# A change to a kernel

A Trainium2 kernel in Tile. Each change is traced through the code before it is run; then its result is given, and at the end why.

## The inputs

From the reference program:

~~~python
D_MODEL = 1024
BATCH = 1
SEQ = 1024
DEPTH = 2
GRID_W = 64
CTX_LEN = 256
EPS = 1e-6
GLA_HEADS = 4
GLA_DK = 32
GLA_DV = 64
GLA_K = GLA_HEADS * GLA_DK
GLA_V = GLA_HEADS * GLA_DV
GATE_RANK = 16
GATE_TEMP = 16.0
GLA_CHUNK = 64
DIFF_HEADS = 4
DIFF_DH = 64
DIFF_DV = 2 * DIFF_DH
DIFF_QK = DIFF_HEADS * 2 * DIFF_DH
DIFF_V = DIFF_HEADS * DIFF_DV
Q_BLOCK = 128
ROPE_BASE = 10000.0
AX_DIM = DIFF_DH // 2
POOL_WINDOWS = (2, 4, 8, 16)
POOL_CH = 64
POOL_W = len(POOL_WINDOWS) * POOL_CH
MIX_WIDTH = GLA_V + DIFF_V + POOL_W
IN_SIZES = (GLA_K, GLA_K, GLA_V, GLA_V, GATE_RANK, GATE_RANK, DIFF_QK, DIFF_QK, DIFF_V, POOL_W)
IN_COLS = GLA_K + GLA_K + GLA_V + GLA_V + GATE_RANK + GATE_RANK + DIFF_QK + DIFF_QK + DIFF_V + POOL_W
N_GROUPS = 4
EXPERTS_PER_GROUP = 4
N_EXPERTS = N_GROUPS * EXPERTS_PER_GROUP
TOP_K = 2
D_EXPERT = 512
MOE_BLOCK = 256
kernel_name = "hybrid_gla_diffattn_pool_hmoe_dit"
~~~

The reference program's inputs, by name, type and shape:

~~~text
x: float32 [1, 1024, 1024]
c: float32 [1, 1024]
ctx: float32 [1, 256, 1024]
c_ctx: float32 [1024]
w_mod: float32 [2, 1024, 6144]
b_mod: float32 [2, 6144]
norm1: float32 [2, 1024]
norm2: float32 [2, 1024]
w_in: float32 [2, 1024, 2592]
w_out: float32 [2, 1024, 1024]
gla_wa2_f: float32 [2, 16, 128]
gla_ba_f: float32 [2, 128]
gla_wa2_b: float32 [2, 16, 128]
gla_ba_b: float32 [2, 128]
gla_norm: float32 [2, 256]
lam_q1: float32 [2, 64]
lam_k1: float32 [2, 64]
lam_q2: float32 [2, 64]
lam_k2: float32 [2, 64]
diff_norm: float32 [2, 512]
pool_w: float32 [2, 4, 64, 64]
pool_scale: float32 [2, 256]
router_wg: float32 [2, 1024, 4]
router_bg: float32 [2, 4]
router_we: float32 [2, 1024, 16]
router_be: float32 [2, 16]
exp_w1: float32 [2, 16, 1024, 512]
exp_w3: float32 [2, 16, 1024, 512]
exp_w2: float32 [2, 16, 512, 1024]
final_norm: float32 [1024]
~~~

## The kernel

This version passes the check below. Parts that the changes do not touch are left out, as marked.

~~~python
import math
from contextlib import ExitStack
import concourse.bass as bass
import concourse.tile as tile
from concourse import mybir
from concourse._compat import with_exitstack
F32 = mybir.dt.float32
F32R = mybir.dt.float32r
BF16 = mybir.dt.bfloat16
I32 = mybir.dt.int32
AF = mybir.ActivationFunctionType
OP = mybir.AluOpType
# ... lines 13 to 15 left out
P = 128
D = 1024
KD = D // P
NCTX = 256
NLAT = 1024
NTOK = NCTX + NLAT
CT = NCTX // P
NTILE = NTOK // P
DEPTH = 2
# ... lines 25 to 27 left out
NG, EPG = 4, 4
NE = NG * EPG
DE = 512
NUNIT = 12
POOL_WINDOWS = (2, 4, 8, 16)
VGA = 304
N_TG = 14
G_QG, G_KG, G_OG, G_PL, G_KD, G_QD = 0, 1, 2, 4, 6, 10
# ... lines 36 to 41 stand in the diff
    return [(0, NCTX, 1), (NCTX, 512, 0), (NCTX + 512, 512, 0)]
@with_exitstack
def backbone_kernel(ctx: ExitStack, tc: tile.TileContext, x, ctx_in, cond, w_mod, b_mod, norm1, norm2, w_in_t, w_in_vg,
                    w_in_vd, w_out, wa2, gla_norm, lam_v, diff_norm, pool_w, pool_scale, router_w, router_b,
                    experts, final_norm, consts, rope, slot0, levels, edges, out, dbg=None, depth=DEPTH):
    nc = tc.nc
    dbg = dbg or {}
    def split(hi, lo, src):
        nc.scalar.activation(out=hi, in_=src, func=AF.Copy)
# ... lines 51 to 55 left out
    def rsqrt_seed(y, v):
        nc.vector.tensor_scalar(out=y.bitcast(I32), in0=v.bitcast(I32), scalar1=1, scalar2=None,
                                op0=OP.logical_shift_right)
        nc.vector.tensor_scalar(out=y.bitcast(I32), in0=y.bitcast(I32), scalar1=-1.0, scalar2=MAGIC,
                                op0=OP.mult, op1=OP.add)
    def rsqrt_step(y, t, v):
# ... lines 62 to 74 stand in the diff
    nc.sync.dma_start(out=cs, in_=consts)
    ident = cs[:, C_ID:C_ID + P]
    mask_d = [cs[:, C_MF:C_MF + P], cs[:, C_MB:C_MB + P]]
    u_d = [cs[:, C_UF:C_UF + 130], cs[:, C_UB:C_UB + 130]]
    blk1 = cs[:, C_BO:C_BO + 2]
    e16 = cs[:, C_E16:C_E16 + 16]
# ... lines 81 to 90 left out
    modd = dram.tile([DEPTH, 2, 6 * D], F32, name="modd")
# ... lines 92 to 107 left out
    NB = 3
    for l in range(depth):
# ... lines 110 to 112 left out
        tiles = list(range(t0, NTILE))
        cap = NTOK if not last else NLAT
        ns = NE * cap
        lst = ctx.enter_context(ExitStack())
        lp = lst.enter_context(tc.tile_pool(name=f"lp{l}", bufs=1))
        slots = dram.tile([ns, 3], F32, name=f"slots{l}")
        nc.scalar.dma_start(out=slots, in_=slot0[0:ns, :])
        cnt_i = lp.tile([P, NE], I32, name="cnt_i")
        ix = lp.tile([P, NB * NE], I32, name="ix")
        sw = lp.tile([P, NB * NE], F32, name="sw")
        yx = lp.tile([P, NB * NE], I32, name="yx")
# ... lines 124 to 127 left out
        di = lp.tile([P, NTILE, 2], I32, name="di")
# ... lines 129 to 139 left out
        with ExitStack() as st:
# ... lines 141 to 145 left out
            def load_raw(src, n):
                parts = 1 if n == P else 2
                raws = []
                for j in range(parts):
# ... lines 150 to 153 left out
                    raws.append(rv)
# ... lines 155 to 173 left out
            with ExitStack() as st1:
                sp = st1.enter_context(tc.tile_pool(name=f"s1{l}", bufs=2, reuse_waits="tile"))
# ... lines 176 to 180 left out
                def mod_round(lm, r):
# ... lines 182 to 185 left out
                    for k in range(KD):
# ... lines 187 to 193 left out
                        yield
# ... lines 195 to 200 left out
                    for g in range(4):
                        nc.scalar.dma_start(out=modd[lm, :, r * 2048 + g * 512:r * 2048 + (g + 1) * 512],
# ... lines 203 to 219 left out
                    yield
# ... lines 221 to 229 left out
                def front(ci):
                    ss = sp.tile([P, 2], F32, name="ss", tag="ss")
                    zf[ci] = hp.tile([P, 2, D], F32, name="zf", tag=f"hl{ci}", bufs=1)
                    for i in range(2):
                        sq = sp.tile([P, D], BF16, name="sq", tag="stg")
                        nc.scalar.activation(out=sq, in_=xf[ci][:, i, :], func=AF.Square, accum_out=ss[:, i:i + 1])
                    nc.vector.tensor_scalar(out=ss, in0=ss, scalar1=1.0 / D, scalar2=EPS, op0=OP.mult, op1=OP.add)
                    rs = rsqrt(sp, ss, [P, 2], "r2")
                    for i in range(2):
                        nc.vector.tensor_scalar(out=zf[ci][:, i, :], in0=xf[ci][:, i, :], scalar1=rs[:, i:i + 1], scalar2=None, op0=OP.mult)
                def turn(ci):
                    c = 1 if ci == 0 else 0
                    hh[ci] = hp.tile([P, KD, 256], F32R, name="hh", tag=f"hh{ci}", bufs=1)
                    for kp in range(KD // 2):
# ... lines 244 to 250 left out
                        for j in range(2):
                            k = 2 * kp + j
                            o = hf[:, k % 4, :]
                            if j == 0:
                                nc.scalar.activation(out=o, in_=tp[:, j, :], func=AF.Identity,
                                                     scale=mod_ab[:, l, c, 1, k:k + 1], bias=mod_ab[:, l, c, 0, k:k + 1])
# ... lines 257 to 259 left out
                        if kp % 2:
                            ks_ = slice(2 * kp - 2, 2 * kp + 2)
                            nc.scalar.activation(out=hh[ci][:, ks_, :], in_=hf, func=AF.Copy)
# ... lines 263 to 271 left out
                for i in range(2):
                    a = sp.tile([64, 256], F32, name=f"aT{i}", bufs=1)
                    nc.gpsimd.memset(a, 1.0)
                    aTs.append(a)
                w2 = sp.tile([64, 256], F32, name="w2", bufs=1)
                def vg_tile(ci, i):
                    t = 2 * ci + i
                    ps = mm_n(wv, VGA, t)
                    nc.scalar.activation(out=vg[:, t, :], in_=ps[:, 0:256], func=AF.Copy)
# ... lines 281 to 295 left out
                wt = [wp.tile([P, 2, KD, P], F32R, name="w", tag="w") for _ in range(2)]
# ... lines 297 to 300 left out
                if l == 0:
# ... lines 302 to 304 left out
                    for _ in mod_round(0, 0):
# ... lines 306 to 325 left out
                for p_, ci in enumerate(order):
# ... lines 327 to 329 left out
                    nc.scalar.activation(out=kT[:, off:off + 256], in_=ps[:, 0:256], func=AF.Copy)
# ... lines 331 to 333 left out
                    if aq:
                        za(*aq[0])
                        zq.append(aq.pop()[0])
                    if p_ + 2 < len(order):
                        front(order[p_ + 2])
                    if not (last and ci == 0):
                        ps = mm_t(wt[0], off, 256)
                        nc.scalar.activation(out=qT[:, off:off + 256], in_=ps[:, 0:256], func=AF.Copy, scale=GDK ** -0.5)
                    if zq:
                        zg(zq.pop())
                    if nx is not None:
# ... lines 345 to 348 left out
                    aq.append((ci, [vg_tile(ci, i) for i in range(2)]))
                mods = [(0, 1), (0, 2), (1, 0)] if l == 0 else [(1, 1), (1, 2)]
                def steps():
                    for a in mods:
                        yield from mod_round(*a)
                ms = steps()
                def ev_og(i):
                    def f(ps, off, n):
                        s = sp.tile([P, 512], F32, name="stg", tag="stg")
                        nc.scalar.activation(out=s[:, :n], in_=ps[:, :n], func=AF.Silu)
                        nc.scalar.dma_start(out=sgs[i, :, off:off + n], in_=s[:, :n])
# ... lines 360 to 363 left out
                def vd_batch(j, w, t):
                    ps = mm_n(w, 256, t)
                    s = sp.tile([P, 512], F32, name="vst", tag="stg")[:, 0:256]
                    nc.scalar.activation(out=s, in_=ps[:, 0:256], func=AF.Copy)
# ... lines 368 to 376 left out
                for ui, u in enumerate(seq):
# ... lines 378 to 386 left out
                    for bi, b in enumerate(bs):
                        b()
                        if aq:
                            za(*aq[0])
                            zq.append(aq.pop()[0])
# ... lines 392 to 396 left out
                        next(ms, None)
                    if ui == 2:
                        nc.scalar.activation(out=la, in_=la, func=AF.Exp, scale=-1.0)
                        nc.scalar.activation(out=la, in_=la, func=AF.Ln, bias=1.0)
                        nc.vector.tensor_tensor(out=la, in0=zm, in1=la, op=OP.subtract)
                for _ in ms:
# ... lines 403 to 414 left out
            wflag = gw.tile([1, 1], I32, name="wflag", bufs=1)
# ... lines 416 to 420 left out
            nc.sync.dma_start(out=gsq[:, 0, 0:4 * DHD], in_=lam_v[l:l + 1, :].to_broadcast([P, 4 * DHD]))
# ... lines 422 to 433 left out
            fw = list(range(NTILE))
            bw = list(range(CT - 1, -1, -1)) + list(range(NTILE - 1, CT - 1, -1))
# ... lines 436 to 442 left out
            def gla_decay(i):
# ... lines 444 to 451 left out
                nc.scalar.activation(out=ek, in_=cc[:, :, 0:P], func=AF.Exp, scale=-1.0)
# ... lines 453 to 468 left out
            def gla_att(i):
# ... lines 470 to 475 left out
                if i < NTILE - 1:
# ... lines 477 to 480 left out
                    nc.scalar.activation(out=g["kn"], in_=kps, func=AF.Copy)
                for d in aps:
                    am = gw.tile([P, GH, P], F32, name="am", tag=f"am{d}", bufs=1)
                    nc.vector.tensor_tensor(out=am, in0=aps[d], in1=mask_d[d].rearrange("p (o t) -> p o t", o=1).to_broadcast([P, GH, P]),
                                            op=OP.mult)
                    g["am", d] = am
            def gla_out(i):
# ... lines 488 to 490 left out
                for d, t in enumerate(slot_t[i]):
# ... lines 492 to 494 left out
                    for pr in range(2):
                        for s in range(1 if spi is None else 2):
                            for q in range(2):
                                h = 2 * pr + q
                                nc.tensor.matmul(ops[64 * q:64 * q + 64, pr, :],
                                                 lhsT=(vg[:, t, 64 * h:64 * h + 64], None if spi is None else spi[:, d, 64 * h:64 * h + 64])[s],
                                                 rhs=(g["am", d], qe[d][i % 2])[s][:, h, :], start=(s == 0), stop=(s == 1 or spi is None),
                                                 tile_position=(0, 64 * q))
                    if t not in seen:
                        seen.add(t)
                        nc.scalar.activation(out=oT[:, :, tsl(t)], in_=ops, func=AF.Copy)
                    else:
                        nc.vector.tensor_tensor(out=oT[:, :, tsl(t)], in0=oT[:, :, tsl(t)], in1=ops, op=OP.add)
                if i < NTILE - 1:
# ... lines 509 to 511 left out
                    if spi is None:
# ... lines 513 to 558 left out
            def gla_general():
                nq = [0]
                for d in range(2):
                    ue = gw.tile([P, 2, 130], F32, name="ue", tag="cc", bufs=1)[:, :, 0:P]
                    nc.sync.dma_start(out=ue, in_=edges[d])
                    st_ = None
                    for i, t in enumerate((fw, bw)[d]):
# ... lines 566 to 610 left out
                        if i < NTILE - 1:
# ... lines 612 to 626 left out
                            st_ = sn
# ... lines 628 to 647 left out
                def f(ps, off, n):
                    s = stg()
                    nc.scalar.activation(out=s[:, :n], in_=ps[:, :n], func=AF.Copy)
                    nc.gpsimd.dma_start(out=dst[:, off:off + n], in_=s[:, :n])
# ... lines 652 to 654 left out
                def f(ps, off, n):
                    s = stg()
                    m = max(0, NCTX - off)
                    if m:
                        nc.scalar.activation(out=s[:, :m], in_=ps[:, :m], func=AF.Copy, scale=sc)
                    if n > m:
                        o = off + m - NCTX
                        cos, sin = rp[:, 0, o:o + n - m], rp[:, 1, o:o + n - m]
                        sw = gw.tile([P, 512], F32, name="sw", tag="sw", bufs=1)[:, 0:n - m]
                        pv, sv = ps[:, m:n], s[:, m:n]
                        nc.vector.stream_shuffle(sw, pv, [(i + 16) % 32 for i in range(32)])
                        nc.vector.scalar_tensor_tensor(out=sv, in0=pv, scalar=sc, in1=cos, op0=OP.mult, op1=OP.mult)
                        nc.vector.scalar_tensor_tensor(out=sw, in0=sw, scalar=sc, in1=sin, op0=OP.mult, op1=OP.mult)
                        nc.vector.tensor_tensor(out=sv, in0=sv, in1=sw, op=OP.add)
                    shl = gw.tile([P, 2, 512], F32R, name="shl", tag="shl")
                    split(shl[:, 0, :n], shl[:, 1, :n], s[:, :n])
                    late.append(lambda: nc.scalar.dma_start(out=dst[:, :, off:off + n].rearrange("a p n -> p a n"),
                                                            in_=shl[:, :, :n].bitcast(F32)))
# ... lines 673 to 679 left out
            done = 0
            npc = len(pieces)
            for ui, (g, ev, lat) in enumerate(seq):
# ... lines 683 to 686 left out
                for bi, (off, n) in enumerate(cl):
# ... lines 688 to 691 left out
                    while pieces and (npc - len(pieces)) * (nb - 512) < done * npc:
# ... lines 693 to 706 left out
        def hbuf(nm, i):
            return wop.tile([P, 2, NTOK], F32R, name=nm, tag=f"{nm}{i}")
        qlz, kks, qhs = [], [], []
        for i in range(2):
            for arr, nm in ((qlz, "ql"), (kks, "kk"), (qhs, "qh")):
                arr.append(hbuf(nm, i))
        qsl = slice(t0 * P, NTOK)
        def head_load(h):
# ... lines 715 to 719 left out
            for kp, qp in parts:
                if kp is not None:
# ... lines 722 to 734 left out
        with ExitStack() as st:
            ap_ = ast.enter_context(tc.tile_pool(name=f"at{l}", bufs=1, reuse_waits="tile"))
            wk = ast.enter_context(tc.tile_pool(name=f"aw{l}", bufs=2, reuse_waits="tile"))
# ... lines 738 to 740 left out
            nt = len(tiles)
# ... lines 742 to 745 left out
            def pool_ops():
# ... lines 747 to 769 left out
                def scale(i, so, n):
# ... lines 771 to 774 left out
                def mat(i, off, n):
# ... lines 776 to 778 left out
                    nc.scalar.activation(out=mix[:, 6 + i, off:off + n], in_=ps[:, :n], func=AF.Copy, scale=psc[:, i:i + 1])
                for i in range(2):
                    pools.append(lambda i=i: load(i))
                    cur = pt_
                    for j in range(2 * i + 2):
                        done = j - 2 * i
                        if done < 0:
                            dsts = [(0, P, sums[j % 2])]
                        elif done == 0:
# ... lines 788 to 790 left out
                        for p0, p1, dst in dsts:
                            pools.append(lambda dst=dst, cur=cur, p0=p0, p1=p1, j=j: add(dst, cur, p0, p1, j))
                        cur = sums[j % 2]
                    pools.append(lambda i=i: edges(i))
                    for so, do, n in seqs:
                        pools.append(lambda i=i, so=so, n=n: (scale(i, so, n), sub(so, n)))
                    for off, n, c in chunks_of(l):
                        if not (last and c):
                            pools.append(lambda i=i, off=off, n=n: mat(i, off, n))
# ... lines 800 to 816 left out
            def expo(u, m):
# ... lines 818 to 822 left out
                nc.scalar.activation(out=pe[:, :nk], in_=u["S", m], func=AF.Exp, bias=u["mx", m], scale=1.0, accum_out=acc)
# ... lines 824 to 842 left out
            def evac(u, j0):
                if ("tp", j0) in u:
                    tp = u["tp", j0]
                    nc.scalar.activation(out=u["aT"][:, j0 * P:j0 * P + tp.shape[-1]], in_=tp, func=AF.Copy)
# ... lines 847 to 851 left out
            def norm_ops(h, oh):
                sqt = wk.tile([P, NTOK], F32, name="osq", tag="osq", bufs=1)
                var = wk.tile([P, nt], F32, name="ovar", tag="ovar", bufs=1)
                yv = wk.tile([P, nt], F32, name="ory", tag="ory", bufs=1)
                tv = wk.tile([P, nt], F32, name="ort", tag="ort", bufs=1)
                def a():
                    nc.gpsimd.tensor_tensor(out=sqt[:, qsl], in0=oh[:, qsl], in1=oh[:, qsl], op=OP.mult)
                def b():
                    vps = pS.tile([P, 512], F32, name="vps", tag="pb", bufs=1)
                    for t in tiles:
# ... lines 862 to 866 left out
                    rsqrt_seed(yv, var)
                def c():
                    rsqrt_step(yv, tv, var)
                def d(off, n):
                    bps = pS.tile([P, 512], F32, name="obp", tag="pb", bufs=1).rearrange("p (a b) -> p a b", a=4)
                    for i in range(n // P):
                        c0 = off // P + i - t0
                        nc.tensor.matmul(bps[:, i, :], lhsT=yv[:, c0:c0 + 1].to_broadcast([P, P]), rhs=ident)
# ... lines 875 to 887 left out
            def wslot(k, q):
# ... lines 889 to 892 left out
                else:
                    nm = ("ql0", "kk0", "qh0", "ql1", "kk1", "qh1")[q - 2]
                    wks[k] = wop.tile([P, 2, NTOK], F32R, name="wk" + nm, tag=nm)[:, :, 0:D]
# ... lines 896 to 903 left out
            def wsplit(j, eng):
                wslot(KO[j], j)
                w = wks[KO[j]]
                nc.scalar.activation(out=w[:, 0, :], in_=wraw[j], func=AF.Copy)
                eng.tensor_tensor(out=w[:, 1, :], in0=wraw[j], in1=w[:, 0, :].bitcast(F32), op=OP.subtract)
            t0r = tiles[0] * P
# ... lines 910 to 920 left out
            def wout_step(i):
                r = i - (len(order) - nt)
# ... lines 923 to 942 left out
            units = []
            todo = []
            ohs = {}
            seq_t = tiles
            order = [(h, t) for h in range(DH) for t in seq_t]
            for i in range(len(order) + 3):
                cur = None
                if i < len(order):
# ... lines 951 to 957 left out
                    units.append(cur)
                p1, p2, p3 = [units[i - j] if j <= i < len(order) + j else None for j in (1, 2, 3)]
# ... lines 960 to 962 left out
                for _ in range(len(todo) if i == len(order) else min(1, len(todo)) if i < len(order) else 0):
# ... lines 964 to 990 left out
                if p3:
                    nc.scalar.activation(out=p3["oh"][:, p3["t"] * P:(p3["t"] + 1) * P], in_=pb[:, 0:P], func=AF.Copy)
# ... lines 993 to 1012 left out
            wk = st.enter_context(tc.tile_pool(name=f"ow{l}", bufs=2, reuse_waits="tile"))
            bc = {}
            xts = {}
            def x_in(i):
                if i >= nt:
                    return
                r0 = tiles[i] * P
# ... lines 1020 to 1027 left out
            for c in ((0,) if last else (1, 0)):
                for nm, off in (("g1", 2 * D), ("sc2", 4 * D), ("sh2", 3 * D)):
                    bc[nm, c] = op1.tile([P, D], F32, name=f"{nm}{c}")
# ... lines 1031 to 1033 left out
            tot = op1.tile([P, NE], F32, name="tot")
            capb = op1.tile([P, NE], F32, name="capb")
# ... lines 1036 to 1039 left out
            for ci, c in enumerate((0,) if last else (1, 0)):
                for nm, off in (("g1", 2 * D), ("sc2", 4 * D), ("sh2", 3 * D)):
                    nc.sync.dma_start(out=bc[nm, c], in_=modd[l, c:c + 1, off:off + D].to_broadcast([P, D]))
                    if ci == 0 and nm == "g1":
                        x_in(0)
                if ci == 0:
                    nc.sync.dma_start(out=wrt, in_=router_w[l])
                    nc.sync.dma_start(out=cbr, in_=router_b[l:l + 1, :].rearrange("o (u n) -> o u n", u=1).to_broadcast([P, 2, 20]))
# ... lines 1048 to 1058 left out
            def tl(nm, shape, n, dt=F32):
                bufs = 3 if nm in ("eg", "wt", "rk", "rbs", "rm", "hot", "eb") else 2 if nm in ("rr", "rw") else 1
                if not n:
                    return wk.tile([P] + shape, dt, name=nm, tag=nm, bufs=bufs)
                return wk.tile([P, 3] + shape[1:], dt, name=nm, tag=nm, bufs=bufs)[:, 0:n]
            def bcx(v, shape):
                return v.to_broadcast([P] + shape)
            def route_a(ts):
                n = len(ts)
                a, b = ts[0], ts[0] + n
                L = lg[:, a:b, 0:4]
                E = lg[:, a:b, 4:20]
                r4b = r4.rearrange("p (o f) -> p o f", o=1).to_broadcast([P, n, 4])
                def first_hot(vals, mx, nm, o):
                    q = tl(nm, [n, 4], n)
# ... lines 1074 to 1079 left out
                    k = tl(nm + "k", [n, 1], n)
# ... lines 1081 to 1087 left out
                ogx = og.rearrange("p t (g o) -> p t g o", o=1).to_broadcast([P, n, 4, 4])
# ... lines 1089 to 1100 left out
                hot = tl("hot", [n, 2, NE], n)
                for j in range(n):
                    nc.vector.tensor_tensor(out=hot[:, j].rearrange("p z (g e) -> p z g e", g=4),
                                            in0=og[:, j, :].rearrange("p (z g e) -> p z g e", z=1, e=1).to_broadcast([P, 2, 4, 4]),
                                            in1=o12[:, j].rearrange("p z (g e) -> p z g e", g=1).to_broadcast([P, 2, 4, 4]), op=OP.mult)
                eb = tl("eb", [n, NE], n, BF16)
# ... lines 1107 to 1114 left out
            def route_mm(ts):
                n, hot, eb, eg, wt = T[ts[0]]
                rp_ = small[:, 32:32 + 2 * n * NE].rearrange("p (a t e) -> p a t e", a=2, e=NE)
                nc.tensor.matmul(rp_[:, 0], lhsT=ltb, rhs=eb)
                nc.tensor.matmul(rp_[:, 1], lhsT=onesb, rhs=eb)
                T[ts[0]] += (rp_,)
            def route_b(ts):
                n, hot, eb, eg, wt, rp_ = T[ts[0]]
                a, b = ts[0], ts[0] + n
                sv = sva[:, a:b]
                rk = tl("rk", [n, NE], n)
                q = tl("rq", [n, 2, NE], n)
                r_ = tl("rj", [n, 2, 1], n)
                lt = tl("rlt", [n, 2, 4], n)
                rm = tl("rm", [n, 2, 1], n)
# ... lines 1130 to 1152 stand in the diff
                t = ts[j]
                R = tl("rr", [2, P], 0)
                nc.vector.tensor_tensor(out=R, in0=it.rearrange("p (o q) -> p o q", o=1).to_broadcast([P, 2, P]),
                                  in1=bcx(rm[:, j], [2, P]), op=OP.is_equal)
                hb = tl("rh", [2, NB * NE], 0)
                eng.tensor_tensor(out=hb.rearrange("p z (b e) -> p z b e", b=NB),
                                  in0=bs[:, j].rearrange("p z (b e) -> p z b e", e=1).to_broadcast([P, 2, NB, NE]),
                                  in1=hot[:, j].rearrange("p z (b e) -> p z b e", b=1).to_broadcast([P, 2, NB, NE]), op=OP.mult)
                rhs = tl("rw", [2, 4, NB * NE], 0)
                eng.tensor_tensor(out=rhs, in0=hb.rearrange("p z (v q) -> p z v q", v=1).to_broadcast([P, 2, 4, NB * NE]),
                                  in1=sva[:, t].rearrange("p z (v q) -> p z v q", q=1).to_broadcast([P, 2, 4, NB * NE]), op=OP.mult)
                T["t", t] = (R, rhs)
            def route_s(t):
                R, rhs = T["t", t]
                for z in range(2):
                    nc.tensor.matmul(slp, lhsT=R[:, z, :], rhs=rhs[:, z], start=(t == tiles[0] and z == 0), stop=(t == tiles[-1] and z == 1))
            def route_c(ts):
                n, hot, rk = T[ts[0]][0], T[ts[0]][1], T[ts[0]][6]
                q = tl("sq_", [n, 2, NE], n)
                for j in range(n):
                    nc.gpsimd.tensor_tensor(out=rk[:, j, :], in0=rk[:, j, :], in1=capb, op=OP.add)
                    nc.gpsimd.tensor_tensor(out=q[:, j], in0=hot[:, j], in1=rk[:, j:j + 1, :].to_broadcast([P, 2, NE]), op=OP.mult)
                w = NE // 2
                while w:
                    nc.gpsimd.tensor_tensor(out=q[:, :, :, 0:w], in0=q[:, :, :, 0:w], in1=q[:, :, :, w:2 * w], op=OP.add)
                    w //= 2
# ... lines 1179 to 1185 stand in the diff
                            route_t(ts, j, eng)
# ... lines 1187 to 1194 stand in the diff
                if n == 0:
                    tms[i] = wk.tile([P, D], F32, name="tm3", tag="tm3")
                    sss[i] = wk.tile([P, 2], F32, name="ss3", tag="ss3")
                tm, xt, ss = tms[i], xts[i], sss[i]
                nc.vector.tensor_tensor(out=tm[:, ns_], in0=yp, in1=bc["g1", c][:, ns_], op=OP.mult)
                nc.vector.tensor_tensor(out=xt[:, ns_], in0=xt[:, ns_], in1=tm[:, ns_], op=OP.add)
                nc.vector.tensor_tensor(out=tm[:, ns_], in0=xt[:, ns_], in1=bc["sc2", c][:, ns_], op=OP.mult)
                sq = wk.tile([P, 512], BF16, name="sq3", tag="sq3")
# ... lines 1203 to 1220 stand in the diff
                if j == 0:
                    hts[i] = wk.tile([P, KD, P], F32, name="h2T", tag="h2T")
                tp = tpt[j]
                for q in range(4):
                    k = 4 * j + q
                    nc.tensor.transpose(tp[:, q, :], tms[i][:, k * P:(k + 1) * P], ident)
                nc.scalar.activation(out=hts[i][:, 4 * j:4 * j + 4, :], in_=tp, func=AF.Copy)
            def logits(i):
                c = 1 if tiles[i] < CT else 0
                for k in range(KD):
                    nc.tensor.matmul(small[:, 0:20], lhsT=hts[i][:, k, :], rhs=wrt[:, k, :], start=(k == 0), stop=(k == KD - 1))
                nc.vector.scalar_tensor_tensor(out=lg[:, tiles[i], :], in0=small[:, 0:20], scalar=sss[i], in1=cbr[:, c, :],
                                               op0=OP.mult, op1=OP.add)
            def mix_in(i):
                if i >= nt:
# ... lines 1236 to 1238 left out
                r0 = tiles[i] * P
                nc.scalar.activation(out=mh, in_=mix[:, :, r0:r0 + P], func=AF.Copy)
# ... lines 1241 to 1250 left out
            fin(0)
# ... lines 1252 to 1256 left out
            slp = py.tile([P, 4, NB * NE], F32, name="slp")
            batches = {j[-1]: tiles[j[0]:j[-1] + 1] for j in [(0, 2), (3, 5)] + ([(6, 6), (7, 7)] if last else [(6, 7), (8, 8), (9, 9)])}
            pend = []
            def slot():
                if pend:
                    pend.pop(0)()
            for i in range(1, nt + 1):
                if i < nt:
# ... lines 1265 to 1270 left out
                if i == 1:
                    for c in ((0,) if last else (1, 0)):
                        o = small[:, 200 + 32 * c:220 + 32 * c]
                        for k in range(KD):
                            nc.tensor.matmul(o, lhsT=mod_sh[:, l, c, k:k + 1].to_broadcast([P, P]), rhs=wrt[:, k, :],
                                             start=(k == 0), stop=(k == KD - 1))
                        nc.vector.tensor_tensor(out=cbr[:, c, :], in0=o, in1=cbr[:, c, :], op=OP.add)
                if i < nt:
                    slot()
                    proj(i, 0, range(4, KD))
                logits(i - 1)
# ... lines 1282 to 1291 stand in the diff
                    slot()
# ... lines 1293 to 1312 stand in the diff
            nc.sync.dma_start(out=dbg["xb"], in_=xb[P:])
            nc.sync.dma_start(out=dbg["h2"], in_=h2s)
        with ExitStack() as st:
            wk = st.enter_context(tc.tile_pool(name=f"mw{l}", bufs=2, reuse_waits="tile"))
            mp1 = st.enter_context(tc.tile_pool(name=f"m1{l}", bufs=1, reuse_waits="tile"))
            pm_ = st.enter_context(tc.tile_pool(name=f"pm{l}", bufs=1, space=PSUM))
            RAW = 8
            g2b = {}
            for c in ((0,) if last else (0, 1)):
                g2b[c] = mp1.tile([P, D], F32, name=f"g2{c}")
            swc = mp1.tile([P, NB * NE], F32, name="swc")
            eo = [EPG * g + i for i in range(EPG) for g in (0, 2, 1, 3)]
            seq = [(e, u) for e in eo for u in range(NUNIT)]
            raws = []
            def fetch():
                if seq:
                    e, u = seq.pop(0)
                    raw = wk.tile([P, D], F32, name="eraw", tag="eraw", bufs=RAW)
                    nc.sync.dma_start(out=raw, in_=experts[l, e, u])
                    raws.append(raw)
            def load_unit(u, more=True):
                raw = raws.pop(0)
                w = wk.tile([P, 2, D], F32R, name="ew", tag="ew", bufs=13)
                nc.scalar.activation(out=w[:, 0, :], in_=raw, func=AF.Copy)
                eng = nc.gpsimd if u % 3 == 2 else nc.vector
                eng.tensor_tensor(out=w[:, 1, :], in0=raw, in1=w[:, 0, :].bitcast(F32), op=OP.subtract)
                if more:
                    fetch()
                return w
# ... lines 1342 to 1357 stand in the diff
                def half(j, tag="xtp"):
                    tp = pm_.tile([P, 4, P], F32, name="xtp", tag=tag, bufs=1 if tag == "xtp" else 2)
                    for i in range(4):
                        nc.tensor.transpose(tp[:, i, :], g[:, (4 * j + i) * P:(4 * j + i + 1) * P], ident)
                    split(xh[:, 4 * j:4 * j + 4, :], xl[:, 4 * j:4 * j + 4, :], tp)
                    nc.vector.tensor_copy(out=xt[0][:, 4 * j:4 * j + 4, 0:P // 2], in_=xl[:, 4 * j:4 * j + 4, 0:P // 2].bitcast(F32))
                return half
            def gain(n, w, wc):
                yt = wk.tile([P, D], F32, name="yt", tag="yt")
                if not last:
                    nc.scalar.activation(out=yt[0:n], in_=g2b[1][0:n], func=AF.Copy, scale=wc[0:n])
                    nc.vector.scalar_tensor_tensor(out=yt[0:n], in0=g2b[0][0:n], scalar=w[0:n], in1=yt[0:n], op0=OP.mult, op1=OP.add)
                return yt
            def scatter(yt, y, n, w, yidx):
                if last:
                    nc.vector.scalar_tensor_tensor(out=yt[0:n], in0=y[0:n], scalar=w[0:n], in1=g2b[0][0:n], op0=OP.mult, op1=OP.mult)
# ... lines 1374 to 1377 left out
            def block(xt, units, wl_, wc_, yidx, side, s):
                xh, xl = xt[0][:, :, P // 2:], xt[1]
                gts = []
                def gtr(g, hf):
# ... lines 1382 to 1387 left out
                    gts.append((gh, gl))
                gs = []
                for hf in range(2):
                    hps = pm_.tile([P, 4, P], F32, name="hps", tag="hps" + s, bufs=2).rearrange("p a b -> p (a b)")
                    for u in range(4):
                        w = units[4 * hf + u]
                        for i in range(2):
                            k = 2 * u + i
                            mm3(hps, xh[:, k, :], xl[:, k, :], w[:, 0, i * 512:(i + 1) * 512], w[:, 1, i * 512:(i + 1) * 512],
                                k == 0, k == KD - 1)
                        if u == 3:
                            g = wk.tile([P, 256], F32, name="g", tag=f"g{s}2", bufs=1)
                            nc.scalar.activation(out=g, in_=hps[:, 0:256], func=AF.Silu)
                            nc.vector.tensor_tensor(out=g, in0=g, in1=hps[:, 256:512], op=OP.mult)
                            gs.append(g)
# ... lines 1403 to 1406 left out
                for f in range(4):
                    gh, gl = gts[f // 2]
                    w = units[8 + f]
# ... lines 1410 to 1419 left out
            def block_half(xt, units, wl_, wc_, yidx):
# ... lines 1421 to 1436 left out
                for hf, q0, n in ((0, 0, 2), (1, 0, 1), (1, 1, 1)):
                    w_ = n * P
                    hps = pm_.tile([P, 2, w_], F32, name="hps", tag="hpse", bufs=2)
                    for k in range(KD):
                        wu = units[4 * hf + k // 2][:, :, (k % 2) * 512:(k % 2 + 1) * 512].rearrange("p a (w q) -> p a w q", w=2)
                        wu = wu[:, :, :, q0 * P:q0 * P + w_]
                        pass2(hps, xw[:, k, 0:P], xw[:, k, R:P], wu[:, 0], wu[:, 1], k == 0, k == KD - 1)
# ... lines 1444 to 1447 left out
                    nc.scalar.activation(out=sv, in_=hps[R:], func=AF.Copy)
                    nc.vector.tensor_tensor(out=sv, in0=hps[0:R], in1=sv, op=OP.add)
                    nc.scalar.activation(out=g, in_=sv[:, 0], func=AF.Silu)
                    nc.vector.tensor_tensor(out=g, in0=g, in1=sv[:, 1], op=OP.mult)
                    gs.append((g, 2 * hf + q0, n))
                yps = pm_.tile([P, 2, 512], F32, name="yps", tag="yps", bufs=1)
                for f in range(4):
                    for n in range(2):
                        ns_ = slice(n * 512, (n + 1) * 512)
                        w = units[8 + f]
# ... lines 1458 to 1461 left out
                for n in range(2):
                    ns_ = slice(n * 512, (n + 1) * 512)
                    nc.scalar.activation(out=s[0:R, ns_], in_=yps[R:, n, :], func=AF.Copy)
                    nc.vector.tensor_tensor(out=s[0:R, ns_], in0=yps[0:R, n, :], in1=s[0:R, ns_], op=OP.add)
                scatter(yt, s, R, wl_, yidx)
            def col(e, b):
# ... lines 1468 to 1479 stand in the diff
                nc.vector.tensor_tensor(out=sw, in0=sw, in1=swc, op=OP.subtract)
            cnt = nc.values_load(cnt_i[0:1, eo[0]:eo[0] + 1], min_val=0, max_val=cap)
            gg[0] = gather(ix[:, col(eo[1], 0)], "xg0")
            gg[1] = gather(ix[:, col(eo[1], 1)], "xg1")
            for ei, e in enumerate(eo):
                x0, x1, x2 = xt_[ei % 2], xt_[2], xt_[(ei + 1) % 2]
                with tc.If(cnt > P + P // 2) as big:
                    g2 = gather(ix[:, col(e, 2)], "yt")
                    p2 = prep(g2, x2)
# ... lines 1489 to 1491 left out
                    block(x1, units, sw[:, col(e, 1)], swc[:, col(e, 1)], yx[:, col(e, 1)], side1, "e")
                    with tc.If(cnt > 2 * P + P // 2) as big2:
                        block(x2, units, sw[:, col(e, 2)], swc[:, col(e, 2)], yx[:, col(e, 2)], idle, "e")
                        with tc.If(cnt > 3 * P):
                            for t in tiles:
# ... lines 1497 to 1500 left out
                            with tc.For_i(e * cap + 3 * P, e * cap + cnt, P) as i:
                                sd = wk.tile([P, 3], F32, name="sd", tag="sd", bufs=1)
                                nc.sync.dma_start(out=sd, in_=slots[bass.ds(i, P), :])
                                si = wk.tile([P, 2], I32, name="si", tag="si", bufs=1)
                                nc.vector.tensor_copy(out=si, in_=sd[:, 0:2])
                                p3 = prep(gather(si[:, 0:1], "yt"), x1)
# ... lines 1507 to 1512 left out
                                block(x1, units, sd[:, 2:3], sd[:, 1:2], si[:, 1:2], idle, "e")
                    with big2.Else():
                        with tc.If(cnt > 2 * P):
                            block_half(x2, units, sw[:, col(e, 2)], swc[:, col(e, 2)], yx[:, col(e, 2)])
                with big.Else():
                    with tc.If(cnt > P):
                        block_half(x1, units, sw[:, col(e, 1)], swc[:, col(e, 1)], yx[:, col(e, 1)])
                nxt = []
                nx = {}
                def side(u):
                    if ei + 1 == NE:
                        return
                    f = eo[ei + 1]
                    nxt.append(load_unit(u))
# ... lines 1527 to 1529 left out
                    if u in (4, 8):
                        nx["p"] = prep(gg[j], (x2, x1)[j])
                    if u in (4, 6, 8, 10):
                        nx["p"](u // 2 % 2)
                    if u in (6, 10) and ei + 2 < NE:
                        gg[j] = gather(ix[:, col(eo[ei + 2], j)], f"xg{j}")
                block(x0, units, sw[:, col(e, 0)], swc[:, col(e, 0)], yx[:, col(e, 0)], side, "")
                if ei + 1 < NE:
                    units, cnt = nxt, nx["c"]
# ... lines 1539 to 1541 left out
        with ExitStack() as st:
            op1 = st.enter_context(tc.tile_pool(name=f"cb{l}", bufs=1))
            wk = st.enter_context(tc.tile_pool(name=f"cw{l}", bufs=3))
            fn = op1.tile([P, D], F32, name="fn")
            nc.scalar.dma_start(out=fn, in_=final_norm.to_broadcast([P, D]))
            for t in tiles:
# ... lines 1548 to 1551 left out
                ss = wk.tile([P, 1], F32, name="ss4", tag="ss4")
                nc.scalar.activation(out=sq, in_=xt, func=AF.Square, accum_out=ss)
                nc.vector.tensor_scalar(out=ss, in0=ss, scalar1=1.0 / D, scalar2=EPS, op0=OP.mult, op1=OP.add)
                rs = rsqrt(wk, ss, [P, 1], "r4")
# ... lines 1556 to 1563 left out
def layout(i):
# ... lines 1565 to 1599 left out
    ex = np.empty((DEPTH, NE, NUNIT, P, D), np.float32)
    for src, o in ((i["exp_w1"], 0), (i["exp_w3"], 256)):
        v = src.reshape(DEPTH, NE, 4, 2, P, 2, 256).transpose(0, 1, 5, 2, 4, 3, 6)
        ex[:, :, 0:8].reshape(DEPTH, NE, 2, 4, P, 2, 512)[..., o:o + 256] = v
    ex[:, :, 8:12] = i["exp_w2"].reshape(DEPTH, NE, 4, P, D)
# ... lines 1605 to 1608 left out
def constants():
# ... lines 1610 to 1642 left out
    s0 = np.zeros((NE * NTOK, 3), np.float32)
    s0[:, 1] = np.arange(NE * NTOK) % P
# ... lines 1645 to 1664 left out
def kernel(**inputs):
# ... lines 1666 to 1668 left out
    from concourse import mybir as _mybir
    from concourse.bass_utils import run_bass_kernel_spmd as _run
# ... lines 1671 to 1673 left out
    for name in _ORDER:
        arrays[f"in_{name}_dram"] = given[name]
        args.append(nc.dram_tensor(f"in_{name}_dram", given[name].shape, _mybir.dt.from_np(given[name].dtype),
                                   kind="ExternalInput").ap())
    args.append(nc.dram_tensor("out_0_dram", (NLAT, D), _mybir.dt.float32, kind="ExternalOutput").ap())
# ... lines 1679 to 1682 left out
~~~

## The check

Each version is built for the chip and then run in the instruction-level simulator with its race detector on. The run must end, and the outputs must be finite and agree with the reference within bounds. A version can fail by a data race, a semaphore race, a deadlock, NaN or inf, wrong values, a read of memory that it has not written, or a refusal by the build. The simulator fills memory that was never written with NaN and refuses most reads of bytes that still belong to an earlier tile. Tile gives a tile its slot at its first write; tiles of one tag take their slots in the order in which the code first writes them, while other ready work may be reordered; a deadlock over slots is found when the kernel is built. The race detector takes semaphore waits and drains, with what follows from them, as order. Queue order serves between TensorE's matmuls and transposes, except in the row-tile case below; on another engine it does not order a compute instruction's write after an earlier compute instruction's read, whatever the distance. It also counts as data races, when nothing orders them, two engines on one PSUM bank and 32-partition quadrant, reads included; two matmuls from different row tiles of one tiling mode into one bank and quadrant; and two Pool instructions in which different Q7 cores both read or both write the same 16 partitions, the cores being counted from each operand's start partition. A wait on an engine's compute instruction covers its earlier compute instructions. Most reads of SBUF or PSUM bytes last written under another tensor's name are refused, padding included.

## Change 1, to the kernel above

~~~diff
--- before.py
+++ after.py
@@ -36,6 +36,7 @@
 C_ID, C_MF, C_MB, C_UF, C_UB, C_LT, C_BO = 0, 128, 256, 384, 514, 644, 772
 C_E16, C_R4, C_PR, C_IW, C_END = 774, 790, 794, 858, 860
 MAGIC = 1597463007.0
+STOP = object()
 GLA_CLIP = 33.0
 GLA_RANGE = math.exp(-32.0)
 def chunks_of(layer):
@@ -62,13 +63,28 @@
         nc.vector.tensor_tensor(out=t, in0=y, in1=y, op=OP.mult)
         nc.vector.scalar_tensor_tensor(out=t, in0=t, scalar=-0.5, in1=v, op0=OP.mult, op1=OP.mult)
         nc.vector.scalar_tensor_tensor(out=y, in0=t, scalar=1.5, in1=y, op0=OP.add, op1=OP.mult)
+    def rsqrt_ops(y, t, v):
+        nc.vector.tensor_scalar(out=y.bitcast(I32), in0=v.bitcast(I32), scalar1=1, scalar2=None,
+                                op0=OP.logical_shift_right)
+        yield
+        nc.vector.tensor_scalar(out=y.bitcast(I32), in0=y.bitcast(I32), scalar1=-1.0, scalar2=MAGIC,
+                                op0=OP.mult, op1=OP.add)
+        for _ in range(3):
+            yield
+            nc.vector.tensor_tensor(out=t, in0=y, in1=y, op=OP.mult)
+            yield
+            nc.vector.scalar_tensor_tensor(out=t, in0=t, scalar=-0.5, in1=v, op0=OP.mult, op1=OP.mult)
+            yield
+            nc.vector.scalar_tensor_tensor(out=y, in0=t, scalar=1.5, in1=y, op0=OP.add, op1=OP.mult)
     def rsqrt(pool, v, shape, name):
         y = pool.tile(shape, F32, name=name + "y", tag=name + "y")
         t = pool.tile(shape, F32, name=name + "t", tag=name + "t")
-        rsqrt_seed(y, v)
-        for _ in range(3):
-            rsqrt_step(y, t, v)
+        weave(rsqrt_ops(y, t, v))
         return y
+    def weave(*gens):
+        gens = list(gens)
+        while gens:
+            gens = [g for g in gens if next(g, STOP) is not STOP]
     cpool = ctx.enter_context(tc.tile_pool(name="const", bufs=1))
     dram = ctx.enter_context(tc.tile_pool(name="dram", bufs=1, space=DRAM))
     cs = cpool.tile([P, C_END], F32, name="cs")
@@ -1130,23 +1146,36 @@
                 bs = tl("rbs", [n, 2, NB], n)
                 for j in range(n):
                     nc.vector.tensor_tensor(out=rk[:, j, :], in0=rp_[:, 0, j, :], in1=tot, op=OP.add)
+                    yield
                     nc.vector.tensor_tensor(out=tot, in0=tot, in1=rp_[:, 1, j, :], op=OP.add)
+                    yield
                 for j in range(n):
                     nc.vector.tensor_tensor(out=q[:, j], in0=hot[:, j], in1=rk[:, j:j + 1, :].to_broadcast([P, 2, NE]), op=OP.mult)
+                    yield
                 nc.vector.tensor_reduce(out=r_, in_=q, axis=AX.X, op=OP.add)
+                yield
                 for j in range(n):
                     nc.vector.tensor_tensor(out=lt[:, j], in0=thr.rearrange("p (o f) -> p o f", o=1).to_broadcast([P, 2, 4]),
                                             in1=bcx(r_[:, j], [2, 4]), op=OP.is_gt)
+                    yield
                 nc.vector.tensor_reduce(out=rm, in_=lt, axis=AX.X, op=OP.add)
+                yield
                 gs = tl("gs", [n, 1], n)
                 nc.vector.tensor_reduce(out=gs, in_=eg, axis=AX.X, op=OP.add)
+                yield
                 nc.vector.scalar_tensor_tensor(out=rm, in0=rm, scalar=float(P), in1=r_, op0=OP.mult, op1=OP.add)
+                yield
                 den = tl("den", [n, 1], n)
                 nc.vector.scalar_tensor_tensor(out=den, in0=wt, scalar=1.0, in1=gs, op0=OP.add, op1=OP.mult)
+                yield
                 nc.vector.tensor_tensor(out=bs, in0=lt[:, :, :, 1:4], in1=lt[:, :, :, 0:3], op=OP.subtract)
+                yield
                 nc.vector.reciprocal(out=den, in_=den)
+                yield
                 nc.vector.tensor_copy(out=sv[:, :, 0, 3:4], in_=den)
+                yield
                 nc.vector.tensor_tensor(out=sv[:, :, 1, 3:4], in0=wt, in1=den, op=OP.mult)
+                yield
                 T[a] += (rk, bs, rm)
             def route_t(ts, j, eng):
                 n, hot, eb, eg, wt, rp_, rk, bs, rm = T[ts[0]]
@@ -1179,7 +1208,7 @@
                 nc.gpsimd.tensor_copy(out=di[:, ts[0]:ts[0] + n, :], in_=q[:, :, :, 0])
             def route_steps(ts, lead, gap, eng):
                 n = len(ts)
-                st_ = [lambda: None] * lead + [lambda: (route_mm(ts), route_b(ts))]
+                st_ = [lambda: None] * lead + [lambda: (route_mm(ts), weave(route_b(ts)))]
                 for j in range(n + gap):
                     def f(j=j):
                         if j < n:
@@ -1187,8 +1216,11 @@
                         if j >= gap:
                             route_s(ts[j - gap])
                     st_.append(f)
+                if ts[0] > tiles[5]:
+                    done.append(ts)
+                    return st_
                 return st_ + [lambda: route_c(ts)]
-            tms, sss = {}, {}
+            tms, sss, done = {}, {}, []
             def evac_y(i, n, yp):
                 c = 1 if tiles[i] < CT else 0
                 ns_ = slice(n * 512, (n + 1) * 512)
@@ -1203,18 +1235,20 @@
                 nc.scalar.activation(out=sq, in_=xt[:, ns_], func=AF.Square, accum_out=ss[:, n:n + 1])
                 if n == 0:
                     nc.vector.tensor_scalar(out=ss[:, 0:1], in0=ss[:, 0:1], scalar1=1.0 / D, scalar2=EPS, op0=OP.mult, op1=OP.add)
-            def fin(i):
+            def fin_ops(i):
                 ss = sss[i]
                 nc.gpsimd.dma_start(out=xb[(tiles[i] + 1) * P:(tiles[i] + 2) * P, :], in_=xts[i])
                 nc.vector.scalar_tensor_tensor(out=ss[:, 0:1], in0=ss[:, 1:2], scalar=1.0 / D, in1=ss[:, 0:1], op0=OP.mult, op1=OP.add)
-                sss[i] = rsqrt(wk, ss[:, 0:1], [P, 1], "r3")
+                y, t = [wk.tile([P, 1], F32, name=nm, tag=nm) for nm in ("r3y", "r3t")]
+                sss[i] = y
+                yield
+                yield from rsqrt_ops(y, t, ss[:, 0:1])
+            def fin(i):
+                weave(fin_ops(i))
             def h2_out(i):
                 c = 1 if tiles[i] < CT else 0
-                if i == nt - 1:
-                    nc.vector.scalar_tensor_tensor(out=tms[i], in0=tms[i], scalar=sss[i], in1=bc["sh2", c], op0=OP.mult, op1=OP.add)
-                else:
-                    nc.scalar.activation(out=tms[i], in_=tms[i], func=AF.Copy, scale=sss[i])
-                    nc.gpsimd.tensor_tensor(out=tms[i], in0=tms[i], in1=bc["sh2", c], op=OP.add)
+                nc.scalar.activation(out=tms[i], in_=tms[i], func=AF.Copy, scale=sss[i])
+                nc.gpsimd.tensor_tensor(out=tms[i], in0=tms[i], in1=bc["sh2", c], op=OP.add)
                 nc.gpsimd.dma_start(out=h2s[tiles[i] * P:(tiles[i] + 1) * P, :], in_=tms[i])
             hts = {}
             def turn2(i, j):
@@ -1282,10 +1316,18 @@
                 if i < nt:
                     evac_y(i, 0, ypt[2 * (i % 2)])
                     h2_out(i - 1)
+                else:
+                    h2_out(i - 1)
                 if i - 1 in batches:
                     route_a(batches[i - 1])
-                    if i < nt:
+                    if i < nt - 1:
                         pend += route_steps(batches[i - 1], 2, 2, nc.gpsimd)
+                    else:
+                        for f in pend:
+                            f()
+                        pend.clear()
+                        if i == nt - 1:
+                            done.append(batches[i - 1])
                 slot()
                 if i < nt:
                     proj(i, 1, range(4))
@@ -1293,20 +1335,29 @@
                     turn2(i, 0)
                     proj(i, 1, range(4, KD))
                     evac_y(i, 1, ypt[2 * (i % 2) + 1])
-                    fin(i)
-                    slot()
-            h2_out(nt - 1)
+                    if i < nt - 1:
+                        fin(i)
+                        slot()
+                    else:
+                        prev = batches[nt - 2]
+                        route_mm(prev)
+                        weave(fin_ops(i), route_b(prev))
+                        route_t(prev, 0, nc.gpsimd)
             lasts = batches[nt - 1]
-            fs = route_steps(lasts, 0, 0, nc.vector)
-            for f in pend + fs[:-1]:
-                f()
+            route_mm(lasts)
+            weave(route_b(lasts))
+            route_t(lasts, 0, nc.vector)
+            route_s(prev[0])
+            route_s(lasts[0])
+            done.append(lasts)
             nc.vector.tensor_copy(out=cnt_i, in_=tot)
             pd = tl("pd", [NB * NE], 0)
             nc.vector.tensor_scalar(out=pd, in0=slp[:, 0, :], scalar1=lane, scalar2=None, op0=OP.mult)
             for o, q in ((ix, 1), (yx, 2)):
                 nc.vector.scalar_tensor_tensor(out=o, in0=slp[:, q, :], scalar=lane, in1=pd, op0=OP.add, op1=OP.subtract)
             nc.vector.tensor_copy(out=sw, in_=slp[:, 3, :])
-            fs[-1]()
+            for ts in done:
+                route_c(ts)
         mst.close()
         if "cnt" in dbg and l == 0:
             nc.sync.dma_start(out=dbg["cnt"], in_=cnt_i)
@@ -1342,16 +1393,18 @@
             st.enter_context(tc.manual_schedule())
             for _ in range(RAW):
                 fetch()
-            units = [load_unit(0, False) for u in range(7)]
-            for _ in range(7):
-                fetch()
-            for c in g2b:
-                nc.sync.dma_start(out=g2b[c], in_=modd[l, c:c + 1, 5 * D:6 * D].to_broadcast([P, D]))
             def gather(idx, tag):
                 g = wk.tile([P, D], F32, name="xg", tag=tag, bufs=2 if tag == "yt" else 1)
                 nc.gpsimd.indirect_dma_start(out=g, out_offset=None, in_=h2s,
                                              in_offset=bass.IndirectOffsetOnAxis(ap=idx, axis=0))
                 return g
+            units = [load_unit(u, False) for u in range(3)]
+            gg = [None, None]
+            for b in (1, 0):
+                gg[b] = gather(ix[:, eo[0] + b * NE:eo[0] + b * NE + 1], f"xg{b}")
+            units += [load_unit(u, False) for u in range(3, 7)]
+            for _ in range(7):
+                fetch()
             xt_ = [[mp1.tile([P, KD, n], F32R, name=f"x{n}{i}") for n in (P + P // 2, P)] for i in range(3)]
             def prep(g, xt):
                 xh, xl = xt[0][:, :, P // 2:], xt[1]
@@ -1468,12 +1521,13 @@
                 return slice(b * NE + e, b * NE + e + 1)
             def idle(u):
                 pass
-            gg = [gather(ix[:, col(eo[0], b)], f"xg{b}") for b in range(2)]
+            for b in (1, 0):
+                pf = prep(gg[b], xt_[2 * b])
+                pf(0, ("hps", "xtp")[b])
+                pf(1, ("hpse", "hpse")[b])
             units += [load_unit(u) for u in range(7, NUNIT)]
-            for b in range(2):
-                pf = prep(gg[b], xt_[2 * b])
-                pf(0, ("xtp", "hps")[b])
-                pf(1, ("hpse", "hpse")[b])
+            for c in g2b:
+                nc.sync.dma_start(out=g2b[c], in_=modd[l, c:c + 1, 5 * D:6 * D].to_broadcast([P, D]))
             if not last:
                 nc.vector.tensor_scalar(out=swc, in0=ix, scalar1=NCTX, scalar2=None, op0=OP.is_lt)
                 nc.vector.tensor_tensor(out=swc, in0=swc, in1=sw, op=OP.mult)
~~~

### Trace

**Step 1. The hunks, in order.**
- H1: adds the sentinel `STOP`.
- H2: `rsqrt_ops` is a generator with the seed and three Newton steps. `rsqrt` drains it through `weave`. Tags are unchanged.
- H3: `route_b` becomes a generator, touching `tot`, `rk`, `small`.
- H4: `route_steps` drains `route_b`. Batches with `ts[0] > tiles[5]` defer `route_c` into `done`.
- H5: `fin_ops` with tags `r3y`, `r3t`. `h2_out` always uses ScalarE plus GpSimd on `tms[i]`.
- H6: `h2_out(nt-1)` moves inside the loop, and `pend` is flushed at `i >= nt-1`.
- H7: the last two batches are routed by hand, and `route_c` runs over `done` at the end. Touches `slp`, `small`, tags `rr`, `rw`, `rk`, `hot`.
- H8: `load_unit(u, False)` is split 3 + 4 around two gathers (`xg1`, `xg0`). The `g2b` DMAs are removed here.
- H9: `prep` is issued before units 7 to 11, in order b = 1, 0, with PSUM tags swapped. The `g2b` DMAs come after.

**Step 2. H1 to H3.** A bare `yield` returns `None`, which is not `STOP`, so `weave` runs each generator to its end. `rsqrt_ops` emits two seed instructions and 3 × 3 steps, matching `rsqrt_seed` and `rsqrt_step`. `T[a] += (rk, bs, rm)` follows the last `yield` and runs on the final `next`. All three call sites of `route_b` sit inside `weave`, so none is left undrained.

**Step 3. H6 and H7, layer 0, nt = 10.** Batch keys are 2 → [0,1,2], 5 → [3,4,5], 7 → [6,7], 8 → [8], 9 → [9].
- i = 3: `pend` gains 2 lead steps, one rank step, 5 slot steps and `route_c`, 9 in all.
- i = 6: the same for [3,4,5]. `3 > 5` is false, so `route_c` stays in the list.
- i = 8: `8 < 9`, batch [6,7]. `6 > 5` holds, so `done = [[6,7]]` and 2 + 1 + 4 = 7 steps join `pend`.
- i = 9: `route_a([8])`, then everything left in `pend` runs, then `done` gains [8]. At the end of the trip come `route_mm([8])`, the weave and `route_t([8], 0, ...)`.
- i = 10: `h2_out(9)`, `route_a([9])`, and `pend` is empty.
- After the loop: `route_mm`, `route_b`, `route_t` for [9], `route_s(8)`, `route_s(9)`.

Is any tile routed twice or never? Each of 0 to 9 gets one `route_t`, one `route_s` and one `route_c`. `tot` is updated in the order [0-2], [3-5], [6,7], [8], [9].

**Step 4. Last layer, nt = 8.** `nt` is inferred from the keys 2, 5, 6, 7, and `tiles` is then 2 to 9. At i = 6, [5,6,7] is queued with its `route_c`, since `5 > tiles[5] = 7` is false. At i = 7 = nt−1, `pend` is flushed and `done = [[8]]`. `prev = batches[6] = [8]` exists, with n = 1, so the single `route_t(prev, 0, ...)` covers it. `lasts = [9]`. All eight tiles are accounted for.

**Step 5. Slot rings under the deferral.** Does a tile wait for a slot whose holder is read only later?
- `rk` has `bufs = 3`. In layer 0 the five batches take slots a, b, c, a, b. Deferred readers are `route_c` of [6,7] (c), [8] (a), [9] (b): three live tiles in three slots. The earlier holders of a and b have their `route_c` in `pend`, flushed by i = 9, before `route_b([8])` writes `rk`.
- `hot` also has 3. `route_a([8])` at i = 9 needs the slot of [0-2], and `route_a([9])` that of [3-5]. The steps of [3-5] precede those of [6,7] in `pend` and are issued by the i = 9 flush. The steps of [0-2] lead `pend` from i = 3, and the `slot()` calls have issued all 9 of them, `route_c` included, by trip 5, before `route_a([8])`, so no cycle forms.
- `rr` and `rw` have 2. With gap 2, [6,7] runs t6, t7, s6, s7, all flushed at i = 9. Then t8, t9 hold both slots and s8, s9 free them.
- `sq_` has 1, and each `route_c` ends by copying `q` into `di` before the next begins.
- Last layer: `rk` runs a, b, c, a with two deferred.

Every ring has room.

**Step 6. PSUM, `small` and `slp`.** `route_mm` writes `small[:, 32:32 + 2*n*NE]`, columns 32 to 63 for n = 1, and `logits` accumulates in columns 0 to 19 of the same bank. The Trainium skill, "PSUM — Partial Sum Buffer", states that a group's first matmul clears the written bits over the whole bank, so a `route_mm` inside an open `logits` group would corrupt it. The eight matmuls of `logits(i)` are traced together in one loop. `route_mm(prev)` comes at the end of trip nt−1, after `logits(nt-2)` and before `logits(nt-1)`, and each of its matmuls is a group by itself. The same page states that matmuls start and complete in program order. `route_mm(lasts)` overwrites columns that `route_b(prev)` reads on VectorE, a write after read on one tile that Tile orders.

`slp` is 4 × 48 × 4 = 768 bytes in its own tile. `start` fires on `tiles[0]`, z = 0, and `stop` on `tiles[-1]`, z = 1, which is `route_s(lasts[0])`, the last one issued.

**Step 7. H5 and the weave.** `fin_ops` touches `ss`, `r3y`, `r3t`, and `route_b` touches none of them. `sss[i] = y` is set before the first `yield`, and `logits(nt-1)` and `h2_out(nt-1)` are traced after the weave has finished `y`. `h2_out(nt-1)` rewrites `tms[nt-1]`, which `turn2` reads unscaled. `turn2(i, 0)` is issued in trip nt−1. The call `turn2(.., 1)` is in lines left out, but `logits(i - 1)` reads all eight k of `hts` and precedes `h2_out(i - 1)` in the trip, so both halves are traced first. The GpSimd operands `tms` and `bc` are SBUF tiles.

**Step 8. Deferred `route_c`.** It modifies `rk` in place, and `route_t` does not use `rk` in any instruction. `cnt_i`, `ix`, `yx`, `sw` come from `tot`, `slp` and `lane` only. `di` is written before `mst.close()`, ahead of the expert stage.

**Step 9. H8.** `load_unit` uses `u` only for the engine: u = 2 and 5 now subtract on `nc.gpsimd` with `raw` and `w` in SBUF, the branch already taken for u = 8 and 11. The `eraw` count: 8 fetched, 7 popped, 7 fetched into the 7 freed slots, 8 pending. The `ew` ring holds 12 of 13. The slice `eo[0] + b*NE` equals `col(eo[0], b)`: columns 16 and 0. `ix` and `h2s` are written in the routing stage, before these gathers. The Pool queue runs: subtract 2, gather 1, gather 0, subtract 5. Each waits only on earlier work, which leaves no cycle under the manual order.

**Step 10. H9.** The lines that create `xt[0]`'s `xl` and `xh` in `prep` are printed, and the pairing `gg[b]` → `xt_[2*b]` is kept. The tuple `("hps", "xtp")[b]` gives b = 1 `xtp` and b = 0 `hps`. Tags and sizes are the same set, so the bank count holds. `hpse` takes 2 of 2 slots. `g2b` is first read in `gain` or `scatter` inside the expert loop, traced after its DMAs. On the sync queue those DMAs now follow five fetches whose slots `load_unit(7..11)` free, and those loads do not read `g2b`.

**Step 11. Weighing.** No step led to a failure. The riskiest new access is the deferred `route_c` on `rk` and `hot`, with three batches live at once in layer 0. The line `bufs = 3 if nm in ("eg", "wt", "rk", "rbs", "rm", "hot", "eb")` closes it, with no slot to spare. The residual risks are a slot deadlock or a PSUM ordering fault in lines left out. The forecast is that the version passes.

Verdict before the run: it passes the check (chance of passing: 82 in 100).

### Result

The version passed the check.

## Why change 1 passed

A near version deadlocked:

~~~text
DeadlockException: Deadlock detected!
Tile hot_11336 (needed by I-11337, InstTensorTensor from kernel.py::1119) is waiting for a slot of tag 'hot' (without tag= or offset=, a tile's tag is its name) of pool 'ow0' (bufs=3); all of that tag's slots are held by hot_10441, hot_10855, hot_11164.
If the tiles on a line above must be live at the same time, raise bufs= for their tag or give some of them another tag.
  line 1731, in kernel: with _tile.TileContext(nc) as tc:
~~~

From that version to this one:

~~~diff
--- before.py
+++ after.py
@@ -1217,6 +1217,8 @@
                             route_s(ts[j - gap])
                     st_.append(f)
-                done.append(ts)
-                return st_
+                if ts[0] > tiles[5]:
+                    done.append(ts)
+                    return st_
+                return st_ + [lambda: route_c(ts)]
             tms, sss, done = {}, {}, []
             def evac_y(i, n, yp):
~~~

The tightest place is the ring of tag `hot` in pool `ow0`. `route_a` writes one `hot` tile per batch, and its last reader is `route_c`, in `in0=hot[:, j]`. The code gives the tag three slots: `bufs = 3 if nm in ("eg", "wt", "rk", "rbs", "rm", "hot", "eb")`. Layer 0 has five batches.

The near version ran `done.append(ts)` for every batch passed to `route_steps`, so each `route_c` was traced after the loop. The first three `hot` tiles, likely hot_10441, hot_10855 and hot_11164, stayed held. The fourth, hot_11336, likely that of batch [8], waited for a slot; the final `route_c` calls are traced on the Pool queue after `route_t(prev, 0, nc.gpsimd)`, which needs that tile. The message states the rule: tiles of one tag that must be live together need as many `bufs`. Tile found this while building, so no program resulted.

The guard `if ts[0] > tiles[5]:` defers only [6,7]; batches [0,1,2] and [3,4,5] keep `lambda: route_c(ts)` in `pend`. With [8] and [9] appended by hand, `done` holds three batches for three slots. At i = 9 `route_a` is traced before the flush, but the four printed `slot()` calls per trip have traced the `route_c` that frees the first slot by trip 5. Chip: not run.

The trace in hindsight. One phrase is false: Step 10 counts `xl` as a view of `xt[0]`, but the printed line takes it from `xt[1]`; nothing in the verdict rests on this. Step 5 decided it: three deferred readers against three slots for `rk` and `hot`, with the early `route_c` calls left in `pend`. The near version's message names `hot`, one of the two tags Step 11 ranked riskiest.

Two points rested on left-out lines: Step 4 inferred `nt` = 8 from the batch keys, and Step 7 placed `turn2(.., 1)` by inference from `logits`. The result settles the slot-deadlock and PSUM-ordering doubts of Step 11 for the build and simulator; the chip is not run.

To carry over. When a change defers a tile's last reader to the end of a loop, count per tag how many tiles stay live until then, in the layer with the most batches, and compare with that tag's `bufs`. Here that means every tag `route_c` reads, `hot` as well as `rk`.
